# A change to a kernel

A Trainium2 kernel in Tile. Each change is traced through the code before it is run; then its result is given, and at the end why.

## The inputs

From the reference program:

~~~python
D_MODEL = 2048
BATCH = 1
SEQ = 256
DEPTH = 1
MEM_LEN = 256
HEAD_DIM = 128
CONV_WIDTH = D_MODEL // 2
ATTN_WIDTH = D_MODEL - CONV_WIDTH
N_ATTN_HEADS = ATTN_WIDTH // HEAD_DIM
CONV_KERNEL = 31
MOBA_BLOCK = 256
MOBA_TOPK = 3
MOBA_Q_CHUNK = 16
N_XATTN_HEADS = 4
XATTN_HEAD_DIM = 128
XATTN_WIDTH = N_XATTN_HEADS * XATTN_HEAD_DIM
D_FF = 5632
ROPE_THETA = 10000.0
RMS_EPS = 1e-6
LN_EPS = 1e-5
FFN_RES_SCALE = 0.5
IN_PROJ_WIDTH = 2 * CONV_WIDTH + 3 * ATTN_WIDTH
NEG_INF = -1e30
kernel_name = 'hybrid_conformer_moba_macaron_layer'
_drawn_inputs = setup_inputs
def setup_inputs(seed: int = 0) -> dict:
    key = jax.random.key(seed)
    ks = jax.random.split(key, 26)
    L = DEPTH
    def w(k, shape, fan_in):
        return jax.random.normal(k, shape, jnp.float32) * (fan_in ** -0.5)
    def gain(k, n):
        return 1.0 + 0.05 * jax.random.normal(k, (L, n), jnp.float32)
    def small(k, shape):
        return 0.02 * jax.random.normal(k, shape, jnp.float32)
    return {
        'x': jax.random.normal(ks[0], (BATCH, SEQ, D_MODEL), jnp.float32),
        'mem': jax.random.normal(ks[1], (BATCH, MEM_LEN, D_MODEL), jnp.float32),
        'ffn1_pre_g': gain(ks[2], D_MODEL),
        'ffn1_w_gu': w(ks[3], (L, D_MODEL, 2 * D_FF), D_MODEL),
        'ffn1_w_down': w(ks[4], (L, D_FF, D_MODEL), D_FF),
        'ffn1_post_g': gain(ks[5], D_MODEL),
        'mix_pre_g': gain(ks[6], D_MODEL),
        'w_in': w(ks[7], (L, D_MODEL, IN_PROJ_WIDTH), D_MODEL),
        'conv_w_dw': w(ks[8], (L, CONV_KERNEL, CONV_WIDTH), CONV_KERNEL),
        'conv_b_dw': small(ks[9], (L, CONV_WIDTH)),
        'conv_ln_g': gain(ks[10], CONV_WIDTH),
        'conv_ln_b': small(ks[11], (L, CONV_WIDTH)),
        'w_out': w(ks[12], (L, CONV_WIDTH + ATTN_WIDTH, D_MODEL), CONV_WIDTH + ATTN_WIDTH),
        'mix_post_g': gain(ks[13], D_MODEL),
        'xattn_pre_g': gain(ks[14], D_MODEL),
        'mem_g': gain(ks[15], D_MODEL),
        'xattn_w_q': w(ks[16], (L, D_MODEL, XATTN_WIDTH), D_MODEL),
        'xattn_w_kv': w(ks[17], (L, D_MODEL, 2 * XATTN_WIDTH), D_MODEL),
        'xattn_w_o': w(ks[18], (L, XATTN_WIDTH, D_MODEL), XATTN_WIDTH),
        'xattn_post_g': gain(ks[19], D_MODEL),
        'ffn2_pre_g': gain(ks[20], D_MODEL),
        'ffn2_w_gu': w(ks[21], (L, D_MODEL, 2 * D_FF), D_MODEL),
        'ffn2_w_down': w(ks[22], (L, D_FF, D_MODEL), D_FF),
        'ffn2_post_g': gain(ks[23], D_MODEL),
    }
def setup_inputs(seed=0):
    import zlib
    import numpy as np
    out = dict(_drawn_inputs(seed))
    spreads = {}
    factors = {'conv_ln_b': 4.165, 'ffn2_pre_g': 2.994, 'ffn2_post_g': 4.301}
    for name, (base, spread) in spreads.items():
        noise = np.random.default_rng([zlib.crc32(name.encode()), seed]).standard_normal(out[name].shape)
        drawn = base * np.exp(spread * noise) if base else spread * noise
        out[name] = __import__('jax').numpy.asarray(drawn.astype(out[name].dtype))
    for name, factor in factors.items():
        out[name] = (out[name] * factor).astype(out[name].dtype)
    return out
~~~

## The kernel

This version passes the check below. Parts that the changes do not touch are left out, as marked.

~~~python
from collections import deque
from contextlib import ExitStack
import concourse.bass as bass
import concourse.tile as tile
from concourse import mybir
from concourse._compat import with_exitstack
F32 = mybir.dt.float32
F32R = mybir.dt.float32r
AF = mybir.ActivationFunctionType
ALU = mybir.AluOpType
AX = mybir.AxisListType
P = 128
S = 256
D = 2048
KT = D // P
DFF = 5632
NG = DFF // 512
KF = DFF // P
TAPS = 31
HEADS = 8
XH = 4
RMS_EPS = 1e-6
# ... lines 23 to 29 stand in the diff
M_COS, M_SIN, M_MASK, M_W = 0, 256, 512, 896
M_PROD = M_W + 8 * TAPS
S_G1, S_GM, S_GX, S_GMEM, S_G2 = 0, 16, 32, 48, 64
S_CW, S_CB, S_LG, S_LB = 80, 80 + 8 * TAPS, 88 + 8 * TAPS, 96 + 8 * TAPS
S_W = 104 + 8 * TAPS
class Background:
    def __init__(self):
        self.main = deque()
        self.dve = deque()
        self.pool = deque()
        self.credit = [0.0, 0.0, 0.0]
    def add(self, fn, dve=0.0, act=0.0, pool=0.0):
        self.main.append((fn, dve, act, pool))
    def cut(self):
        self.main.append(None)
    def spend(self, dve, act, pool):
        for n, c in enumerate((dve, act, pool)):
            self.credit[n] -= c
    def step(self):
        self.credit = [min(c + d, d) for c, d in zip(self.credit, (STEP_DVE, STEP_ACT, STEP_POOL))]
        while self.main:
            p = self.main.popleft()
            if p is None:
                break
            p[0]()
            self.spend(*p[1:])
        while self.dve and self.credit[0] > 0:
            self.dve.popleft()()
            self.spend(0.4, 0.0, 0.0)
        while self.pool and self.credit[1] > 0 and self.credit[2] > 0:
            self.pool.popleft()()
            self.spend(0.0, 0.4, 0.7)
# ... lines 62 to 71 left out
class Weights:
    def __init__(self, nc, pool, chunk, sm):
        self.nc, self.pool, self.chunk, self.sm = nc, pool, chunk, sm
        self.entries = []
        self.raw, self.hi, self.lo = {}, {}, {}
        self.n_raw = self.n_hi = self.n_lo = self.pos = 0
        self.marks = []
        self.limit = None
    def add(self, src, gains=None, key=None):
        self.entries.append((src, gains, key))
    def load(self, upto):
        while self.n_raw < min(upto + 1, len(self.entries)):
            t = self.pool.tile([P, 1024], F32, name="raw", bufs=RAW)
            self.nc.sync.dma_start(t, self.entries[self.n_raw][0])
            self.raw[self.n_raw] = t
            self.n_raw += 1
    def parts(self, i):
        gains = self.entries[i][1]
        if gains is None:
            return [(slice(0, 1024), None)]
        n = 1024 // len(gains)
        return [(slice(e * n, (e + 1) * n), self.sm[:, g:g + 1]) for e, g in enumerate(gains)]
    def split_hi(self, upto):
        while self.n_hi < min(upto + 1, len(self.entries)):
# ... lines 96 to 104 left out
                self.hi[key] = self.pool.tile([P, 1024], F32R, name="hi", bufs=HI)
# ... lines 106 to 118 left out
                self.lo[key] = self.pool.tile([P, 1024], F32R, name="lo", bufs=LO)
# ... lines 120 to 128 left out
    def ahead(self, hi=None, lo=None):
        i = self.pos
        hi = HI - 1 if hi is None else hi
        lo = LO - 1 if lo is None else lo
# ... lines 133 to 148 left out
def layer_kernel(ctx: ExitStack, tc: tile.TileContext, x, mem, eye, consts, smalls, post_g,
                 f1_gu, f1_down, w_in, w_out, x_q, x_k, x_v, x_o, f2_gu, f2_down, out):
    nc = tc.nc
    cp = ctx.enter_context(tc.tile_pool(name="cp", bufs=1))
    wp = ctx.enter_context(tc.tile_pool(name="wp", bufs=3))
    ap = ctx.enter_context(tc.tile_pool(name="ap", bufs=1))
    pp = ctx.enter_context(tc.tile_pool(name="pp", bufs=8, space=bass.MemoryType.PSUM))
    ctx.enter_context(tc.manual_schedule())
    bg = Background()
    def bank():
        return pp.tile([P, 512], F32, name="ps")
    def tmp():
        return ap.tile([P, 512], F32, name="tmp", bufs=TMP)
    def chunk(dt=F32R):
        if dt == F32R:
            return ap.tile([P, 4, 2, 256], F32R, tag="chunk", bufs=15, name="ck")
        return ap.tile([P, 2048], F32, tag="chunk", bufs=15, name="cf")
    def scal(n=1):
        return ap.tile([P, n], F32, name=f"scal{n}", bufs=10)
    def two(v):
        return v.rearrange("p (a b) -> p a b", a=2)
    def bc2(rb):
        return rb[:, None, :].to_broadcast([P, 2, 256])
    h = cp.tile([P, 2, D], F32, name="h")
# ... lines 173 to 185 stand in the diff
            for k in range(KT):
                W.add(gu[g, k], [gain + k])
        for hf in range(2):
            for k in range(KF):
                W.add(down[hf, k])
                extra(hf, k)
        W.mark()
    def kv_extra(half, hf, k, at):
        if hf == 1 and k in at:
            u = at.index(k)
            W.add(x_k[half, u], [S_GMEM + 4 * u + e for e in range(4)], ("k", half, u))
    add_ffn(f1_gu, f1_down, S_G1, lambda hf, k: kv_extra(0, hf, k, KV_AT1))
    for g in (0, 1, 3, 2, 4):
        for k in range(KT):
            W.add(w_in[g, k], [S_GM + k])
    for hf in range(2):
        for k in range(KT):
            W.add(w_out[hf, k])
            kv_extra(1, hf, k, KV_AT2)
    W.mark()
    for u in range(8):
        W.add(x_q[u], [S_GX + 2 * u, S_GX + 2 * u + 1])
    for u in range(8):
        W.add(x_v[u // 4, u % 4], [S_GMEM + 4 * (u % 4) + e for e in range(4)])
# ... lines 210 to 214 left out
    def step(mm, k):
        W.ahead()
        hi, lo = W.take()
        mm(k, hi, lo)
        bg.step()
    def rsqrt_of(ssq, n, eps_col, scale):
        s1 = ssq
        if n > 1:
            s1 = scal()
            nc.vector.reduce_sum(s1, ssq, axis=AX.X)
        s2 = scal()
        nc.scalar.activation(s2, s1, AF.Sqrt, bias=eps[:, eps_col:eps_col + 1], scale=scale)
        r = scal()
        nc.vector.reciprocal(r, s2)
        return r
    def transposes(src):
        ps = bank()
        for i in range(4):
            nc.tensor.transpose(ps[:, i * P:(i + 1) * P], src[:, i * P:(i + 1) * P], ident)
        return ps.rearrange("p (k s) -> p k s", k=4)
    def square_sum(src, dst):
        junk = tmp()
        nc.scalar.activation(junk[:, :src.shape[-1]], src, AF.Square, accum_out=dst)
    def make_hi(hi, src):
# ... lines 239 to 253 stand in the diff
            self.xT = [None] * 4
            self.ps = {}
            self.ssq = [scal(4) for _ in range(2)]
        def tr(self, t, c):
            if self.xT[c] is None:
                self.xT[c] = chunk()
            self.ps[t, c] = transposes(self.src(t, c))
        def part(self, t, c, e):
            return self.xT[c][:, :, e, t * P:(t + 1) * P]
        def hi(self, t, c):
            make_hi(self.part(t, c, 0), self.ps[t, c])
        def lo(self, t, c):
            make_lo(self.part(t, c, 1), self.ps.pop((t, c)), self.part(t, c, 0))
        def sq(self, t, c):
# ... lines 268 to 275 stand in the diff
            for t in range(2):
                if before is not None:
                    bg.add(lambda t=t: before(t, c), dve=0.66)
                bg.add(lambda t=t: self.tr(t, c))
            bg.cut()
            for t in range(2):
# ... lines 282 to 299 stand in the diff
                             skip_group_check=True)
            nc.tensor.matmul(ps[:, o:o + 256], w, xk[:, 1, :], start=False, stop=False,
                             skip_group_check=True)
        for j, (ps, o) in enumerate(regions):
            nc.tensor.matmul(ps[:, o:o + 256], lo[:, j * P:(j + 1) * P], xk[:, 0, :],
                             start=False, stop=last, skip_group_check=True)
    def proj(pss, first, last, hi, lo, xk, t, n0=0):
        xh = xk[:, 0, t * P:(t + 1) * P]
        xl = xk[:, 1, t * P:(t + 1) * P]
        cols = [slice((n0 + n) * 512, (n0 + n + 1) * 512) for n in range(len(pss))]
        for ps, c in zip(pss, cols):
            nc.tensor.matmul(ps, xh, hi[:, c], start=first, stop=False)
        for ps, c in zip(pss, cols):
            nc.tensor.matmul(ps, xl, hi[:, c], start=False, stop=False)
        for ps, c in zip(pss, cols):
            nc.tensor.matmul(ps, xh, lo[:, c], start=False, stop=last)
# ... lines 316 to 326 stand in the diff
        def cols(self, t, c):
            if self.fg[c // 2] is None:
                self.fg[c // 2] = ap.tile([P, 2, 1024], F32, tag="fg", bufs=2, name="fg")
            return self.fg[c // 2][:, t, (c % 2) * 512:(c % 2 + 1) * 512]
        def gain(self, t, c, ps):
# ... lines 332 to 339 stand in the diff
    def down(nk, lhs, post, hook=None, tail=TAIL):
        for hf in range(2):
            pss = [[bank() for _ in range(2)] for _ in range(2)]
            held = []
            def mm(k, hi, lo):
                if hf == 1 and k >= nk - tail:
                    held.append((k, hi, lo))
                    return
                for t in range(2):
                    proj(pss[t], k == 0, k == nk - 1, hi, lo, lhs(k), t)
            for k in range(nk):
                if hf == 1 and k == nk - tail - 2:
                    W.limit = W.marks.pop(0)
                    warm_sqrt()
                step(mm, k)
                if hook is not None:
                    hook(hf, k)
            if hf == 0:
                for t in range(2):
                    for n in range(2):
                        bg.add(lambda t=t, n=n, ps=pss[t][n]: post.gain(t, n, ps), dve=0.6)
                        bg.add(lambda t=t, n=n, ps=pss[t][n]: post.square(t, n, ps), act=0.6)
                    bg.cut()
        bg.flush()
        for t in range(2):
            for n in range(2):
# ... lines 366 to 392 stand in the diff
        rows.hi(1, 0)
        post.update(1, 1)
        rows.lo(1, 0)
        rows.hi(0, 1)
        rows.lo(0, 1)
        W.ahead(0, 0)
        fill()
        rows.tr(1, 1)
        rows.hi(1, 1)
        rows.lo(1, 1)
        W.ahead(1, 1)
# ... lines 404 to 414 stand in the diff
            bg.add(lambda c=c: rows.tr(1, c))
# ... lines 416 to 448 stand in the diff
        nm, ss, r = scal(2), scal(2), scal(2)
        def peak():
            for t in range(2):
                nc.vector.reduce_max(nm[:, t:t + 1], srcs[t], axis=AX.X, negate=True)
            for t in range(2):
                nc.scalar.activation(dsts[t], srcs[t], AF.Exp, bias=nm[:, t:t + 1], accum_out=ss[:, t:t + 1])
        def scale():
            nc.vector.reciprocal(r, ss)
# ... lines 457 to 466 left out
        for _ in range(3):
# ... lines 468 to 472 left out
    def kv_k(half):
        box = []
        def piece(u):
            if u == 0:
                box.append(bank())
            ps = box[0]
            hi, lo = W.held(("k", half, u))
            for e in range(4):
                k = 4 * u + e
                proj_T([(ps, 0), (ps, 256)], k == 0, k == KT - 1, hi[:, e * 256:], lo[:, e * 256:],
                       mem_rows[0].x(k))
            if u == 3:
                nc.vector.tensor_tensor(kT[half], two(ps), bc2(mem_rows[0].rb), ALU.mult)
        return [lambda u=u: piece(u) for u in range(4)]
    rows = Rows(h_rows)
    for c in range(4):
# ... lines 489 to 498 stand in the diff
    rows.queue_norm()
    def ffn1_hook(hf, k):
# ... lines 501 to 507 stand in the diff
    mx = chunk(F32)
    nc.scalar.dma_start(mx[:, 0:M_W], consts)
    cosr = mx[:, M_COS:M_COS + 256]
    sinr = mx[:, M_SIN:M_SIN + 256]
    mask = mx[:, M_MASK:M_MASK + 384]
    whalf = mx[:, M_W:M_W + 8 * TAPS]
    def tables():
        nc.vector.tensor_tensor(cosr, cosr, rows.rb, ALU.mult)
        nc.vector.tensor_tensor(sinr, sinr, rows.rb, ALU.mult)
        nc.vector.tensor_scalar(whalf, sm[:, S_CW:S_CW + 8 * TAPS], 0.5, None, ALU.mult)
    bg.add(tables, dve=1.0)
    bg.cut()
    yv = ap.tile([P, 2048], F32, tag="fg", bufs=2, name="yv").rearrange("p (c s) -> p c s", c=8)
    cv = ap.tile([P, 2048], F32, tag="fg", bufs=2, name="cv").rearrange("p (c s) -> p c s", c=8)
    def tap_dve(ct, s):
        w = whalf[:, ct * TAPS + TAPS - 1 - s:ct * TAPS + TAPS - s]
        if s == 0:
            nc.vector.tensor_scalar(cv[:, ct, :], yv[:, ct, :], w,
                                    sm[:, S_CB + ct:S_CB + ct + 1], ALU.mult, ALU.add)
        else:
            nc.vector.scalar_tensor_tensor(cv[:, ct, s:], yv[:, ct, :S - s], w, cv[:, ct, s:],
                                           ALU.mult, ALU.add)
    def tap_pool(ct, s):
        w = whalf[:, ct * TAPS + TAPS - 1 - s:ct * TAPS + TAPS - s]
        if s == 0:
            nc.scalar.activation(cv[:, ct, :], yv[:, ct, :], AF.Identity, scale=w,
                                 bias=sm[:, S_CB + ct:S_CB + ct + 1])
        else:
            pr = mx[:, M_PROD + (s % 3) * 256:M_PROD + (s % 3 + 1) * 256]
            nc.scalar.activation(pr[:, :S - s], yv[:, ct, :S - s], AF.Copy, scale=w)
            nc.gpsimd.tensor_tensor(cv[:, ct, s:], cv[:, ct, s:], pr[:, :S - s], ALU.add)
    def in_group():
        pss = [bank() for _ in range(4)]
        def mm(k, hi, lo):
            proj_T(regions_of(pss), k == 0, k == KT - 1, hi, lo, rows.x(k))
        for k in range(KT):
# ... lines 544 to 561 stand in the diff
                for s in range(TAPS):
# ... lines 563 to 570 stand in the diff
                nc.scalar.copy(sw[0][0:64], pss[i][64:128])
                nc.scalar.copy(sw[0][64:128], pss[i][0:64])
            def turn(i=i, sw=sw):
# ... lines 574 to 583 stand in the diff
    qk = []
    def attn_stages(hh):
        g, j = hh // 4, hh % 4
        o = (hh % 2) * 512
        kk = 8 + hh
        st = {}
# ... lines 590 to 604 left out
        def scale():
# ... lines 606 to 615 left out
        def values():
# ... lines 617 to 621 left out
            hi_, lo_ = (cT[kk // 4][:, kk % 4, e, :] for e in range(2))
            make_hi(hi_, o_[:, :256])
            make_lo(lo_, o_[:, :256], hi_)
        return [(scores, 0, 0), (soft, 1.3, 0.9), (scale, 0.7, 0), (turn, 0, 0.6), (values, 0.4, 0.4)]
    def queue_heads(heads):
        stages = [attn_stages(hh) for hh in heads]
        for n in range(len(stages) + 4):
            for i in range(len(stages)):
                if 0 <= n - i < 5:
                    fn, d, a = stages[i][n - i]
# ... lines 632 to 660 stand in the diff
            nc.vector.tensor_tensor(cc, cc, bc2(rv), ALU.mult)
            for e in range(2):
                ct = 2 * i + e
# ... lines 664 to 679 stand in the diff
            bg.add(lambda i=i: act(i), dve=0.6, act=0.9)
            bg.cut()
    def split_conv():
        def first():
            cT[0:2] = [chunk(), chunk()]
        def hi(i):
            c = slice(2 * (i % 2), 2 * (i % 2) + 2)
            make_hi(cT[i // 2][:, c, 0, :], cv[:, 2 * i:2 * i + 2, :])
        def lo(i):
            c = slice(2 * (i % 2), 2 * (i % 2) + 2)
            make_lo(cT[i // 2][:, c, 1, :], cv[:, 2 * i:2 * i + 2, :], cT[i // 2][:, c, 0, :])
        bg.add(first)
        for i in range(4):
            bg.add(lambda i=i: hi(i), act=0.6)
            bg.add(lambda i=i: lo(i), dve=0.6)
            bg.cut()
    queue_glu(0, in_group())
# ... lines 697 to 703 stand in the diff
            proj(vps[t], k == 0, k == KT - 1, hi, lo, rows.x(k), t)
    normed = False
    for k in range(KT):
        step(mm_v, k)
        if not normed and (k == 10 or not (bg.dve or bg.pool)):
            bg.flush_taps()
            queue_ln()
            normed = True
    vm = chunk(F32).rearrange("p (t c) -> p t c", t=2)
    for t in range(2):
        for n in range(2):
            bg.add(lambda t=t, n=n: nc.vector.tensor_scalar(vm[:, t, n * 512:(n + 1) * 512], vps[t][n],
                                                            rows.rs[t], None, ALU.mult), dve=0.6)
        bg.cut()
    queue_heads(range(4))
    for _ in range(2):
        bg.cut()
    split_conv()
# ... lines 722 to 730 stand in the diff
    kT[1] = two(xa[:, 0:512])
    qx = xa[:, 512:1536]
    boundary(post, last, rows, kv_k(1))
    qps = [bank() for _ in range(2)]
# ... lines 735 to 767 left out
    for n in range(XH + 3):
        for i in range(XH):
            if 0 <= n - i < 4:
                fn, d, a = xs[i][n - i]
                bg.add(fn, dve=d, act=a)
        bg.cut()
    vps = [bank() for _ in range(2)]
    vx = chunk(F32)[:, 0:1024].rearrange("p (c t n) -> p c t n", c=2, t=2)
    def mm_xv(u, hi, lo):
        for e in range(4):
            k = 4 * (u % 4) + e
            xk = mem_rows[0].x(k)
# ... lines 780 to 786 left out
    def v_out(c):
        for t in range(2):
            nc.vector.tensor_scalar(vx[:, c, t], vps[c][:, t * 256:(t + 1) * 256], mem_rows[0].rs[t], None,
                                    ALU.mult)
    for u in range(8):
        step(mm_xv, u)
        if u == 3:
            v_out(0)
    v_out(1)
# ... lines 796 to 802 stand in the diff
            nc.tensor.matmul(o_[:, :256], vx[:, hh // 2, t, (hh % 2) * P:(hh % 2 + 1) * P],
                             pxT[:, hh * 512 + t * 256:hh * 512 + (t + 1) * 256], start=t == 0, stop=t == 1)
        make_hi(oT[:, hh, 0, :], o_[:, :256])
        make_lo(oT[:, hh, 1, :], o_[:, :256], oT[:, hh, 0, :])
    for hh in range(XH):
        x_values(hh)
    W.ahead(2, 2)
    wo = [W.held(("o", u)) for u in range(8)]
    ps0 = [bank() for _ in range(4)]
    for hf in range(2):
        for k in range(XH):
            proj(ps0[2 * hf:2 * hf + 2], k == 0, k == XH - 1, *wo[4 * hf + k], oT[:, k], 0)
    W.ahead()
    rows = Rows(h_rows)
# ... lines 817 to 822 stand in the diff
        post.update(0, c)
    for c in range(4):
        ps1.append(bank())
        for k in range(XH):
            proj([ps1[c]], k == 0, k == XH - 1, *wo[4 * (c // 2) + k], oT[:, k], 1, c % 2)
        if c == 2:
            rows.tr(0, 0)
            rows.tr(0, 1)
# ... lines 831 to 836 stand in the diff
    post.square(1, 3, ps1[3])
    post.rstd(1)
    post.update(1, 0)
    post.gain(1, 3, ps1[3])
    rows.tr(1, 0)
    rows.hi(1, 0)
    rows.lo(1, 0)
    post.update(1, 1)
    bg.add(lambda: rows.tr(1, 1))
# ... lines 846 to 872 stand in the diff
        return np.asarray(g).reshape(-1, P).T
    def gu(w):
        return w.reshape(KT, P, 2, NG, 512).transpose(3, 0, 1, 2, 4).reshape(NG, KT, P, 1024)
    def halves(w, nk):
        return w.reshape(nk, P, 2, 1024).transpose(2, 0, 1, 3)
    def quads(w):
        return w.reshape(4, 4, P, 2, 256).transpose(3, 0, 2, 1, 4).reshape(2, 4, P, 1024)
# ... lines 880 to 886 left out
    mask[:, 0:P] = mask[:, 256:] = np.where(np.arange(P)[None, :] <= np.arange(P)[:, None], 0.0, -1e30)
    consts = np.concatenate([np.concatenate([cos, cos]),
                             np.concatenate([-sin, sin]), mask], axis=1).astype(np.float32)
    cw = w["conv_w_dw"][0].reshape(TAPS, 8, P).transpose(2, 1, 0).reshape(P, 8 * TAPS)
    smalls = np.concatenate([cols(w["ffn1_pre_g"][0]), cols(w["mix_pre_g"][0]), cols(w["xattn_pre_g"][0]),
                             cols(w["mem_g"][0]), cols(w["ffn2_pre_g"][0]), cw, cols(w["conv_b_dw"][0]),
                             cols(w["conv_ln_g"][0]), cols(w["conv_ln_b"][0])], axis=1)
    post = np.concatenate([w["ffn1_post_g"], w["mix_post_g"], w["xattn_post_g"], w["ffn2_post_g"]], axis=0)
    wi = w["w_in"][0].reshape(KT, P, 5, 1024)
    a, g, q, k, v = (wi[:, :, n] for n in range(5))
    w_in = np.stack([np.concatenate([a[..., :512], g[..., :512]], -1),
                     np.concatenate([a[..., 512:], g[..., 512:]], -1), v,
                     np.concatenate([q[..., :512], k[..., :512]], -1),
                     np.concatenate([q[..., 512:], k[..., 512:]], -1)])
    kv = w["xattn_w_kv"][0]
    return [("x", w["x"][0]), ("mem", w["mem"][0]), ("eye", np.eye(P, dtype=np.float32)), ("consts", consts), ("smalls", smalls), ("post_g", post),
            ("f1_gu", gu(w["ffn1_w_gu"][0])), ("f1_down", halves(w["ffn1_w_down"][0], KF)),
            ("w_in", w_in), ("w_out", halves(w["w_out"][0], KT)),
            ("x_q", pairs(w["xattn_w_q"][0])), ("x_k", quads(kv[:, :512])), ("x_v", quads(kv[:, 512:])),
            ("x_o", halves(w["xattn_w_o"][0], XH)),
            ("f2_gu", gu(w["ffn2_w_gu"][0])), ("f2_down", halves(w["ffn2_w_down"][0], KF))]
def kernel(**inputs):
# ... lines 909 to 915 left out
    for name, a in _arrange(inputs):
        a = np.ascontiguousarray(a)
        arrays[f"in_{name}_dram"] = a
        args.append(nc.dram_tensor(f"in_{name}_dram", a.shape, _mybir.dt.from_np(a.dtype),
                                   kind="ExternalInput").ap())
    args.append(nc.dram_tensor("out_0_dram", (1, S, D), F32, kind="ExternalOutput").ap())
# ... lines 922 to 925 left out
~~~

## The check

Each version is built for the chip and then run in the instruction-level simulator with its race detector on. The run must end, and the outputs must be finite and agree with the reference within bounds. A version can fail by a data race, a semaphore race, a deadlock, NaN or inf, wrong values, a read of memory that it has not written, or a refusal by the build. The simulator fills memory that was never written with NaN and refuses most reads of bytes that still belong to an earlier tile. Tile gives a tile its slot at its first write; tiles of one tag take their slots in the order in which the code first writes them, while other ready work may be reordered; a deadlock over slots is found when the kernel is built. The race detector takes semaphore waits and drains, with what follows from them, as order. Queue order serves between TensorE's matmuls and transposes, except in the row-tile case below; on another engine it does not order a compute instruction's write after an earlier compute instruction's read, whatever the distance. It also counts as data races, when nothing orders them, two engines on one PSUM bank and 32-partition quadrant, reads included; two matmuls from different row tiles of one tiling mode into one bank and quadrant; and two Pool instructions in which different Q7 cores both read or both write the same 16 partitions, the cores being counted from each operand's start partition. A wait on an engine's compute instruction covers its earlier compute instructions. Most reads of SBUF or PSUM bytes last written under another tensor's name are refused, padding included.

## Change 1, to the kernel above

~~~diff
--- before.py
+++ after.py
@@ -23,7 +23,7 @@
 LN_EPS = 1e-5
 SCALE = 128.0 ** -0.5
 RAW, HI, LO, TMP = 4, 4, 3, 2
-STEP_DVE, STEP_ACT, STEP_POOL = 1.3, 1.4, 2.5
+STEP_DVE, STEP_ACT, STEP_POOL = 1.2, 1.3, 2.4
 TAIL = 3
 KV_AT1 = [36, 37, 38, 39]
 KV_AT2 = [6, 7, 8, 9]
@@ -173,13 +173,12 @@
     ident = cp.tile([P, P], F32, name="ident")
     nc.scalar.dma_start(ident, eye)
     sm = cp.tile([P, S_W], F32, name="sm")
-    nc.scalar.dma_start(sm, smalls)
+    nc.scalar.dma_start(sm[:, 0:S_CW], smalls[:, 0:S_CW])
     ones = cp.tile([P, P], F32, name="ones")
     nc.vector.memset(ones, 1.0)
-    eps = cp.tile([P, 3], F32, name="eps")
+    eps = cp.tile([P, 2], F32, name="eps")
     nc.vector.memset(eps[:, 0:1], RMS_EPS)
-    nc.vector.memset(eps[:, 1:2], 4.0 * RMS_EPS)
-    nc.vector.memset(eps[:, 2:3], LN_EPS)
+    nc.vector.memset(eps[:, 1:2], LN_EPS)
     W = Weights(nc, wp, chunk, sm)
     def add_ffn(gu, down, gain, extra):
         for g in range(NG):
@@ -239,15 +238,6 @@
         nc.scalar.activation(hi, src, AF.Copy)
     def make_lo(lo, src, hi):
         nc.vector.tensor_tensor(lo, src, hi.bitcast(F32), ALU.subtract)
-    def row_bcast(rs):
-        ps = bank()
-        for t in range(2):
-            dg = ap.tile([P, P], F32, name="dg", bufs=1)
-            nc.vector.tensor_scalar(dg, ident, rs[t], None, ALU.mult)
-            nc.tensor.matmul(ps[:, t * P:(t + 1) * P], ones, dg, start=True, stop=True)
-        rb = ap.tile([P, 256], F32, name="rb", bufs=2)
-        nc.scalar.copy(rb, ps[:, :256])
-        return rb
     class Rows:
         def __init__(self, src):
             self.src = src
@@ -268,8 +258,15 @@
             square_sum(self.src(t, c), self.ssq[t][:, c:c + 1])
         def rstd(self):
             self.rs = [rsqrt_of(self.ssq[t], 4, 0, 1.0 / D) for t in range(2)]
+        def diag(self):
+            self.dg = tmp()[:, 0:256]
+            for t in range(2):
+                nc.vector.tensor_scalar(self.dg[:, t * P:(t + 1) * P], ident, self.rs[t], None, ALU.mult)
         def bcast(self):
-            self.rb = row_bcast(self.rs)
+            ps = bank()
+            nc.tensor.matmul(ps[:, :256], ones, self.dg, start=True, stop=True)
+            self.rb = ap.tile([P, 256], F32, name="rb", bufs=2)
+            nc.scalar.copy(self.rb, ps[:, :256])
         def x(self, k):
             return self.xT[k // 4][:, k % 4]
         def queue_chunk(self, c, before=None):
@@ -282,18 +279,30 @@
                 bg.add(lambda t=t: self.hi(t, c), act=0.5)
                 bg.add(lambda t=t: self.lo(t, c), dve=0.6)
             bg.cut()
-        def queue_norm(self):
-            for c in range(4):
-                for t in range(2):
-                    bg.add(lambda t=t, c=c: self.sq(t, c), act=0.6)
+        def queue_sq(self, c):
+            for t in range(2):
+                bg.add(lambda t=t: self.sq(t, c), act=0.6)
+        def queue_norm(self, done=0):
+            for c in range(done, 4):
+                self.queue_sq(c)
                 bg.cut()
-            bg.add(self.rstd, dve=0.6, act=0.4)
-            bg.cut()
-            bg.add(self.bcast, dve=0.4, act=0.4)
+            bg.add(self.rstd, dve=0.4, act=0.4)
+            bg.add(self.diag, dve=0.4)
+            bg.cut()
+            bg.add(self.bcast, act=0.4)
             bg.cut()
     def h_rows(t, c):
         return h[:, t, c * 512:(c + 1) * 512]
-    def proj_T(regions, first, last, hi, lo, xk):
+    def proj_T(regions, first, last, hi, lo, xk, parts_first=False):
+        if parts_first:
+            for e in range(2):
+                for j, (ps, o) in enumerate(regions):
+                    nc.tensor.matmul(ps[:, o:o + 256], hi[:, j * P:(j + 1) * P], xk[:, e, :],
+                                     start=first and o == 0 and e == 0, stop=False, skip_group_check=True)
+            for j, (ps, o) in enumerate(regions):
+                nc.tensor.matmul(ps[:, o:o + 256], lo[:, j * P:(j + 1) * P], xk[:, 0, :],
+                                 start=False, stop=last, skip_group_check=True)
+            return
         for j, (ps, o) in enumerate(regions):
             w = hi[:, j * P:(j + 1) * P]
             nc.tensor.matmul(ps[:, o:o + 256], w, xk[:, 0, :], start=first and o == 0, stop=False,
@@ -316,11 +325,11 @@
     def regions_of(pss):
         return [(b, o) for b in pss for o in (0, 256)]
     class Post:
-        def __init__(self, row, eps_col, factor):
+        def __init__(self, row, factor):
             self.gb = chunk(F32)
             nc.scalar.dma_start(self.gb, bass.AP(tensor=post_g.tensor, offset=post_g.offset + row * D,
                                                  ap=[[0, P], [1, D]]))
-            self.eps_col, self.factor = eps_col, factor
+            self.factor = factor
             self.ssq = [scal(4) for _ in range(2)]
             self.fg = [None, None]
             self.rs = [None, None]
@@ -332,8 +341,16 @@
             nc.vector.tensor_tensor(self.cols(t, c), ps, self.gb[:, c * 512:(c + 1) * 512], ALU.mult)
         def square(self, t, c, ps):
             square_sum(ps, self.ssq[t][:, c:c + 1])
+        def early(self, t):
+            s1 = scal()
+            nc.vector.reduce_sum(s1, self.ssq[t][:, 0:3], axis=AX.X)
+            self.bias = scal()
+            nc.vector.tensor_scalar(self.bias, s1, self.factor / D, self.factor * RMS_EPS, ALU.mult, ALU.add)
         def rstd(self, t):
-            self.rs[t] = rsqrt_of(self.ssq[t], 4, self.eps_col, self.factor / D)
+            s2 = scal()
+            nc.scalar.activation(s2, self.ssq[t][:, 3:4], AF.Sqrt, bias=self.bias, scale=self.factor / D)
+            self.rs[t] = scal()
+            nc.vector.reciprocal(self.rs[t], s2)
         def update(self, t, c):
             nc.vector.scalar_tensor_tensor(h_rows(t, c), self.cols(t, c), self.rs[t], h_rows(t, c),
                                            ALU.mult, ALU.add)
@@ -366,27 +383,31 @@
                 for k, hi, lo in held:
                     proj([pss[t][n]], k == 0, k == nk - 1, hi, lo, lhs(k), t, n)
         W.limit = None
-        for n in range(2):
-            post.square(0, 2 + n, pss[0][n])
-            post.gain(0, 2 + n, pss[0][n])
+        post.square(0, 2, pss[0][0])
+        post.gain(0, 2, pss[0][0])
+        post.early(0)
+        post.square(0, 3, pss[0][1])
         post.rstd(0)
+        post.gain(0, 3, pss[0][1])
         return pss[1]
     def boundary(post, last, rows, fillers):
         fillers = deque(fillers)
         def fill():
             if fillers:
                 fillers.popleft()()
-        for c in range(4):
-            post.update(0, c)
-        for n in range(2):
-            post.square(1, 2 + n, last[n])
-            post.gain(1, 2 + n, last[n])
+        post.square(1, 2, last[0])
+        post.update(0, 0)
+        post.gain(1, 2, last[0])
+        post.early(1)
+        post.update(0, 1)
+        post.square(1, 3, last[1])
         post.rstd(1)
         fill()
         for c in range(2):
             rows.tr(0, c)
         rows.hi(0, 0)
         post.update(1, 0)
+        post.gain(1, 3, last[1])
         rows.lo(0, 0)
         fill()
         rows.tr(1, 0)
@@ -404,11 +425,13 @@
         while fillers:
             fill()
         queue_rest(post, rows)
-    def queue_rest(post, rows):
+    def queue_rest(post, rows, early=False):
         for c in (2, 3):
-            if (0, c) not in rows.ps:
-                bg.add(lambda c=c: rows.tr(0, c))
+            if not early:
+                bg.add(lambda c=c: post.update(0, c), dve=0.7)
+            bg.add(lambda c=c: rows.tr(0, c))
             bg.add(lambda c=c: post.update(1, c), dve=0.7)
+            rows.queue_sq(c - 2)
             bg.cut()
             bg.add(lambda c=c: rows.hi(0, c), act=0.5)
             bg.add(lambda c=c: rows.lo(0, c), dve=0.6)
@@ -416,33 +439,40 @@
             bg.cut()
             bg.add(lambda c=c: rows.hi(1, c), act=0.5)
             bg.add(lambda c=c: rows.lo(1, c), dve=0.6)
-        rows.queue_norm()
+        rows.queue_sq(2)
+        bg.cut()
+        rows.queue_norm(3)
     def warm_sqrt():
         nc.scalar.activation(scal(), eps[:, 0:1], AF.Sqrt)
+    def queue_gate(G, U, rows, hi_, lo_):
+        box = []
+        def gate():
+            box.append(tmp())
+            nc.vector.tensor_tensor(two(box[0]), two(G), bc2(rows.rb), ALU.mult)
+            nc.scalar.activation(box[0], box[0], AF.Silu)
+        def product():
+            s = box[0]
+            nc.vector.tensor_tensor(s, U, s, ALU.mult)
+            nc.vector.tensor_tensor(two(s), two(s), bc2(rows.rb), ALU.mult)
+            make_hi(hi_, two(s))
+        bg.add(gate, dve=0.6, act=0.5)
+        bg.cut()
+        bg.add(product, dve=1.2, act=0.5)
+        bg.cut()
+        bg.add(lambda: make_lo(lo_, two(box[0]), hi_), dve=0.6)
     def gate_up(rows):
         hT = []
         for g in range(NG):
             G = [bank() for _ in range(2)]
             U = [bank() for _ in range(2)]
             def mm(k, hi, lo):
-                proj_T(regions_of(G + U), k == 0, k == KT - 1, hi, lo, rows.x(k))
+                proj_T(regions_of(G + U), k == 0, k == KT - 1, hi, lo, rows.x(k), g == 0 and k == 0)
             for k in range(KT):
                 step(mm, k)
             ck = chunk()
             hT.append(ck)
             for i in range(2):
-                s = tmp()
-                hi_ = ck[:, 2 * i:2 * i + 2, 0, :]
-                lo_ = ck[:, 2 * i:2 * i + 2, 1, :]
-                bg.add(lambda s=s, p=G[i]: nc.vector.tensor_tensor(two(s), two(p), bc2(rows.rb), ALU.mult),
-                       dve=0.6)
-                bg.add(lambda s=s: nc.scalar.activation(s, s, AF.Silu), act=0.5)
-                bg.cut()
-                bg.add(lambda s=s, p=U[i]: nc.vector.tensor_tensor(s, p, s, ALU.mult), dve=0.6)
-                bg.add(lambda s=s: nc.vector.tensor_tensor(two(s), two(s), bc2(rows.rb), ALU.mult), dve=0.6)
-                bg.add(lambda s=s, o=hi_: make_hi(o, two(s)), act=0.5)
-                bg.cut()
-                bg.add(lambda s=s, o=lo_, q=hi_: make_lo(o, two(s), q), dve=0.6)
+                queue_gate(G[i], U[i], rows, ck[:, 2 * i:2 * i + 2, 0, :], ck[:, 2 * i:2 * i + 2, 1, :])
             bg.cut()
         return hT
     def softmax(srcs, dsts, d):
@@ -489,10 +519,12 @@
         for t in range(2):
             nc.sync.dma_start(h_rows(t, c), x[t * P:(t + 1) * P, c * 512:(c + 1) * 512])
         W.load(c)
+    nc.scalar.dma_start(sm[:, S_CW:S_W], smalls[:, S_CW:S_W])
     for t in range(2):
         rows.tr(t, 0)
+    rows.hi(0, 0)
+    nc.vector.tensor_copy(rows.part(1, 0, 0), rows.ps[1, 0])
     for t in range(2):
-        rows.hi(t, 0)
         rows.lo(t, 0)
     for c in range(1, 4):
         rows.queue_chunk(c)
@@ -501,7 +533,7 @@
         if hf == 1 and k == 8:
             mem_prep()
     hT = gate_up(rows)
-    post = Post(0, 1, 4.0)
+    post = Post(0, 4.0)
     last = down(KF, lambda k: hT[k // 4][:, k % 4], post, ffn1_hook)
     rows = Rows(h_rows)
     boundary(post, last, rows, kv_k(0))
@@ -544,18 +576,20 @@
             step(mm, k)
         return pss
     def queue_glu(g, pss):
-        ss = [tmp() for _ in range(2)]
+        ss = [None, None]
+        def gate(i):
+            ss[i] = tmp()
+            nc.vector.tensor_tensor(two(ss[i]), two(pss[2 + i]), bc2(rows.rb), ALU.mult)
+            nc.scalar.activation(ss[i], ss[i], AF.Tanh, scale=0.5)
+        def product(i):
+            c0 = 4 * g + 2 * i
+            nc.vector.scalar_tensor_tensor(ss[i], ss[i], 1.0, pss[i], ALU.add, ALU.mult)
+            nc.gpsimd.tensor_tensor(yv[:, c0:c0 + 2, :], two(ss[i]), bc2(rows.rb), ALU.mult)
         for i in range(2):
-            bg.add(lambda i=i: nc.vector.tensor_tensor(two(ss[i]), two(pss[2 + i]), bc2(rows.rb), ALU.mult),
-                   dve=0.6)
-            bg.add(lambda i=i: nc.scalar.activation(ss[i], ss[i], AF.Tanh, scale=0.5), act=0.5)
+            bg.add(lambda i=i: gate(i), dve=0.6, act=0.5)
         bg.cut()
         for i in range(2):
-            c0 = 4 * g + 2 * i
-            bg.add(lambda i=i: nc.vector.scalar_tensor_tensor(ss[i], ss[i], 1.0, pss[i], ALU.add, ALU.mult),
-                   dve=0.7)
-            bg.add(lambda i=i, c0=c0: nc.gpsimd.tensor_tensor(yv[:, c0:c0 + 2, :], two(ss[i]), bc2(rows.rb),
-                                                              ALU.mult), pool=1.2)
+            bg.add(lambda i=i: product(i), dve=0.7, pool=1.2)
         bg.cut()
         def taps():
             for i in range(2):
@@ -563,8 +597,8 @@
                     bg.dve.append(lambda a=4 * g + 2 * i, b=s: tap_dve(a, b))
                     bg.pool.append(lambda a=4 * g + 2 * i + 1, b=s: tap_pool(a, b))
         bg.add(taps)
-    def queue_rope(pss, dst):
-        for i in range(4):
+    def queue_rope(pss, dst, on_dve):
+        for n, i in enumerate((0, 2, 1, 3)):
             sw = [None]
             def swap(i=i, sw=sw):
                 sw[0] = tmp()
@@ -574,10 +608,10 @@
                 d = dst[:, i * 512:(i + 1) * 512]
                 nc.vector.tensor_tensor(two(d), two(pss[i]), bc2(cosr), ALU.mult)
                 nc.gpsimd.tensor_tensor(two(sw[0]), two(sw[0]), bc2(sinr), ALU.mult)
-                nc.gpsimd.tensor_tensor(d, d, sw[0], ALU.add)
+                (nc.vector if on_dve else nc.gpsimd).tensor_tensor(d, d, sw[0], ALU.add)
             bg.add(swap, act=1.1)
             bg.add(turn, dve=0.6, pool=2.4)
-            if i % 2:
+            if n % 2:
                 bg.cut()
     cT = [None] * 4
     att = []
@@ -632,29 +666,33 @@
                     bg.add(fn, dve=d, act=a)
             bg.cut()
     def queue_ln():
-        mean = mx[:, M_PROD:M_PROD + 256]
-        sd = mx[:, M_PROD + 256:M_PROD + 512]
-        rv = mx[:, M_PROD + 512:M_PROD + 768]
+        mean = mx[:, M_PROD + 512:M_PROD + 768]
+        sd = mx[:, M_PROD:M_PROD + 256]
+        rv = mx[:, M_PROD + 256:M_PROD + 512]
         st = {}
+        acc = mx[:, M_PROD:M_PROD + 512]
         def sums():
+            nc.gpsimd.tensor_tensor(two(acc), cv[:, 0:2, :], cv[:, 2:4, :], ALU.add)
+            for i in (4, 6):
+                nc.gpsimd.tensor_tensor(two(acc), two(acc), cv[:, i:i + 2, :], ALU.add)
+        def means():
             st["m"] = mps = bank()
-            for ct in range(8):
-                nc.tensor.matmul(mps[:, :256], ones, cv[:, ct, :], start=ct == 0, stop=ct == 7)
-        def means():
-            nc.vector.tensor_scalar(mean, st["m"][:, :256], 1.0 / 1024, None, ALU.mult)
+            for e in range(2):
+                nc.tensor.matmul(mps[:, :256], ones, acc[:, e * 256:(e + 1) * 256], start=e == 0, stop=e == 1)
+            nc.vector.tensor_scalar(mean, mps[:, :256], 1.0 / 1024, None, ALU.mult)
         def center(i):
             cc = cv[:, 2 * i:2 * i + 2, :]
             nc.vector.tensor_tensor(cc, cc, bc2(mean), ALU.subtract)
-            st[i] = tmp()
+            st[i] = acc if i == 0 else tmp()
             nc.scalar.activation(two(st[i]), cc, AF.Square)
-        def squares(i):
-            if i == 0:
-                st["v"] = bank()
+            if i:
+                nc.gpsimd.tensor_tensor(acc, acc, st[i], ALU.add)
+        def squares():
+            st["v"] = bank()
             for e in range(2):
-                nc.tensor.matmul(st["v"][:, :256], ones, two(st[i])[:, e, :], start=i == 0 and e == 0,
-                                 stop=i == 3 and e == 1)
+                nc.tensor.matmul(st["v"][:, :256], ones, acc[:, e * 256:(e + 1) * 256], start=e == 0, stop=e == 1)
         def spread():
-            nc.scalar.activation(sd, st["v"][:, :256], AF.Sqrt, bias=eps[:, 2:3], scale=1.0 / 1024)
+            nc.scalar.activation(sd, st["v"][:, :256], AF.Sqrt, bias=eps[:, 1:2], scale=1.0 / 1024)
             nc.vector.reciprocal(rv, sd)
         def act(i):
             cc = cv[:, 2 * i:2 * i + 2, :]
@@ -664,16 +702,17 @@
                 nc.scalar.activation(cv[:, ct, :], cv[:, ct, :], AF.Silu,
                                      scale=sm[:, S_LG + ct:S_LG + ct + 1],
                                      bias=sm[:, S_LB + ct:S_LB + ct + 1])
-        bg.add(sums)
+        bg.add(sums, pool=3.7)
+        bg.cut()
         bg.cut()
         bg.add(means, dve=0.3)
+        bg.cut()
         for i in range(4):
             bg.add(lambda i=i: center(i), dve=0.6, act=0.6)
             if i % 2:
                 bg.cut()
-                for e in (i - 1, i):
-                    bg.add(lambda e=e: squares(e))
-        bg.cut()
+        bg.cut()
+        bg.add(squares)
         bg.add(spread, dve=1.7, act=0.4)
         bg.cut()
         for i in range(4):
@@ -697,7 +736,7 @@
     queue_glu(1, in_group())
     pss = in_group()
     qk.append(chunk(F32))
-    queue_rope(pss, qk[0])
+    queue_rope(pss, qk[0], False)
     vps = [[bank() for _ in range(2)] for _ in range(2)]
     def mm_v(k, hi, lo):
         for t in range(2):
@@ -722,9 +761,10 @@
     pss = in_group()
     bg.flush()
     qk.append(chunk(F32))
-    queue_rope(pss, qk[1])
+    queue_rope(pss, qk[1], True)
+    bg.cut()
     queue_heads(range(4, 8))
-    post = Post(1, 0, 1.0)
+    post = Post(1, 1.0)
     last = down(KT, lambda k: cT[k // 4][:, k % 4], post)
     rows = Rows(h_rows)
     xa = chunk(F32)
@@ -796,7 +836,7 @@
     bg.flush()
     warm_sqrt()
     oT = chunk()
-    post = Post(2, 0, 1.0)
+    post = Post(2, 1.0)
     def x_values(hh):
         o_ = bank()
         for t in range(2):
@@ -817,6 +857,8 @@
     for c in range(4):
         post.square(0, c, ps0[c])
         post.gain(0, c, ps0[c])
+        if c == 2:
+            post.early(0)
     post.rstd(0)
     ps1 = []
     for c in range(4):
@@ -831,6 +873,7 @@
     for c in range(3):
         post.square(1, c, ps1[c])
         post.gain(1, c, ps1[c])
+    post.early(1)
     for c in range(2):
         rows.hi(0, c)
         rows.lo(0, c)
@@ -846,27 +889,38 @@
     bg.cut()
     bg.add(lambda: rows.hi(1, 1), act=0.5)
     bg.add(lambda: rows.lo(1, 1), dve=0.6)
-    queue_rest(post, rows)
+    queue_rest(post, rows, True)
     hT = gate_up(rows)
-    post = Post(3, 1, 4.0)
+    post = Post(3, 4.0)
     last = down(KF, lambda k: hT[k // 4][:, k % 4], post)
     def store(t, c, eng):
         eng.dma_start(out[0, t * P:(t + 1) * P, c * 512:(c + 1) * 512], h_rows(t, c))
-    for c in range(4):
-        post.update(0, c)
-        store(0, c, nc.sync)
-    for n in range(2):
-        post.square(1, 2 + n, last[n])
-        if n == 0:
-            post.gain(1, 2, last[0])
+    def update_pool(t, c):
+        v = tmp()
+        nc.scalar.activation(v, post.cols(t, c), AF.Copy, scale=post.rs[t])
+        nc.gpsimd.tensor_tensor(h_rows(t, c), h_rows(t, c), v, ALU.add)
+    post.square(1, 2, last[0])
+    update_pool(0, 0)
+    store(0, 0, nc.sync)
+    post.update(0, 1)
+    store(0, 1, nc.sync)
+    post.gain(1, 2, last[0])
+    post.early(1)
+    post.update(0, 2)
+    store(0, 2, nc.sync)
+    post.square(1, 3, last[1])
     post.rstd(1)
-    for c in range(2):
-        post.update(1, c)
-        store(1, c, nc.sync)
+    update_pool(0, 3)
+    store(0, 3, nc.sync)
     post.gain(1, 3, last[1])
-    for c in (2, 3):
-        post.update(1, c)
-        store(1, c, nc.scalar)
+    post.update(1, 3)
+    store(1, 3, nc.scalar)
+    post.update(1, 2)
+    store(1, 2, nc.sync)
+    post.update(1, 1)
+    store(1, 1, nc.scalar)
+    update_pool(1, 0)
+    store(1, 0, nc.sync)
 def _arrange(i):
     import numpy as np
     def cols(g):
~~~

### Trace

1. Hunks in order.
- `STEP_*` drops to 1.2, 1.3, 2.4, which changes the pacing of queued taps.
- `sm` is loaded by two DMAs split at `S_CW`. `eps` shrinks to two columns.
- `row_bcast` goes. `diag` writes a `tmp`, and `bcast` uses one matmul and the `rb` tag.
- `queue_sq`/`queue_norm(done)`: the squares may be queued earlier.
- `proj_T` gets `parts_first`.
- `Post` loses `eps_col` and gains `early`, with `self.bias`.
- `down`/`boundary`/`queue_rest`: post operations are reordered.
- `queue_gate`, `queue_glu`: `tmp` is now taken inside the queued function.
- Start: one `hi` moves to Vector.
- `queue_rope`: order 0, 2, 1, 3, and the final add on Vector or Pool.
- `queue_ln`: Pool sums into `acc`, new slices of `mx`, more cuts, PSUM banks taken later.
- A cut before the second `queue_heads`. Cross-attention uses `early`. The final stores are reordered, with `update_pool`.

2. `eps`: the uses are `eps_col` 0 in `Rows.rstd`, `eps[:, 1:2]` in `spread`, and column 0 in `warm_sqrt`. Column 1 now holds `LN_EPS`. Column 2 is no longer read in the printed lines. Closed.

3. `diag` then `bcast`: `self.dg` is one of two `tmp` slots, written at both halves by `tensor_scalar`. The matmul reads all 256 columns in the next step. Nothing between them in `queue_norm` takes a `tmp`. `ones.T @ diag` over 256 columns gives the same row broadcast, and the write covers `ps[:, :256]` with `start=True`. Closed.

4. `early`: does the statistic still include eps? `bias = s1*factor/D + factor*RMS_EPS`, then `Sqrt(scale*ssq3 + bias)` with scale `factor/D`. For factor 4 this is sqrt(4·(mean+eps)), the former value with `4.0 * RMS_EPS`. `ssq` columns 0, 1 are squared at `hf == 0` and flushed, column 2 before `early`, column 3 before `rstd`. `self.bias` for t=1 replaces the attribute only after `rstd(0)` was written, in `down` and in cross-attention alike. Values agree.

5. `boundary`: `update(0, 0)` and `update(0, 1)` come before `rows.tr(0, c)` for c in 0, 1. `update(0, 2)` and `update(0, 3)` move to `queue_rest` ahead of `tr(0, c)`. `gain(1, 3)` precedes `update(1, 3)`. With `early=True` the cross-attention path has updated all four t=0 chunks already. `queue_sq(0)` and `(1)` read chunks updated by the direct code; `queue_sq(2)` follows `update(1, 2)`. Each chunk is squared once, 3 by `queue_norm(3)`.

6. `proj_T` with `parts_first`: at e=0 the o=0 region has `start`, then o=256 of that bank follows with its bits cleared, so it overwrites; later parts add. The Trainium skill states exactly this overwrite for a second group at disjoint columns. Sound.

7. `queue_gate`: `tmp` taken in `gate`, last read in `lo`. `lo` of i=0 and `gate` of i=1 fall in one step, `lo` first. `queue_glu`: two gates take two slots and both products follow one step later. `queue_rope`: `swap`, `turn`, `swap`, `turn` releases in turn. Two slots suffice.

8. `queue_ln` values: `M_PROD` = 896 + 248 = 1144; `acc` is 1144..1656, `mean` 1656..1912, inside 2048. `acc` sums even channels in one half and odd in the other, and two matmuls add both. `sd` and `rv` overwrite `acc` only after the `squares` matmuls that feed them. Pool operands are all SBUF. Arithmetic holds.

9. `queue_ln` banks: is a bank always free? `pp` has 8. `vps` holds 4 from `mm_v` k=0 until the `vm` evacuations, which are queued after the LN items. `pss = in_group()` follows `split_conv()` directly and writes 4 more at its k=0. So an LN bank first written after that k=0 would be a ninth.

10. When is `queue_ln` called? At k == 10, or sooner if `bg.dve` and `bg.pool` are empty. The Vector taps number 124, at 0.4 each: 49.6. Adding glu(1) at 1.2 + 1.4 and rope at 2.4 gives 54.6, at 1.2 per step about 45 steps. Taps begin at step 3 of the second `in_group`; its 14 steps, 16 in the third group and 11 through k=10 make 41. So taps remain and the call is at k=10, after that `step`. Rope occupied two steps of `mm_v`, so `main` is empty by then.

11. The new queue: sums, cut, cut, means, cut, c0, c1, cut, c2, c3, cut, cut, squares, spread, cut, act0, cut, and so on. `step` pops until one `None`, so a lone cut uses a whole step.
- k=11: sums.
- k=12: nothing.
- k=13: means; bank m is written and read.
- k=14: c0, c1.
- k=15: c2, c3, cut.
- `in_group` k=0: its matmuls write all four `pss` banks, then `bg.step` pops the second cut only.
- `in_group` k=1: `squares` takes `st["v"] = bank()`.

12. At that point 4 `vps` + 4 `pss` fill the 8 banks. `vps[0]` is first read by the `vm` items behind spread and act0..act3, about five steps later. `pss` is read by rope after the group ends. The `squares` matmul waits for a bank; `spread` on Scalar waits for that matmul; `reciprocal(rv, sd)` on Vector waits for `spread`; the `vm` evacuations are issued on Vector behind it, and Vector is a strict FIFO in the Trainium skill. The cycle closes.

13. Did the old pacing avoid this? Old: k=11 sums, means, c0, c1; k=12 first squares (bank v), c2, c3; k=13 the last squares; k=14 spread. Bank v was finished before `in_group`. The three extra steps move it past. Could the scheduler hoist the `vm` reads? `tc.manual_schedule()` is entered, which points to code order being kept; if ready work were hoisted, the cycle would open. That is the remaining doubt.

14. The tail: `update_pool` reads `cols` through Scalar into a `tmp`, then Pool adds into `h`, all SBUF, and stores follow each update. `gain(1, 3)` precedes `update(1, 3)`. No fault appears there.

15. Weighing: values close everywhere; the one fault is the ninth PSUM bank in `squares` during the last `in_group`, set by counts that do not depend on timing. The forecast is a slot deadlock found at build.

Verdict before the run: it deadlocks (chance of passing: 22 in 100).

### Result

The version deadlocked.

~~~text
DeadlockException: Deadlock detected!
Tile ps_9935 (needed by I-9936, InstMatmult from kernel.py::693) is waiting for a slot of tag 'ps' (without tag= or offset=, a tile's tag is its name) of pool 'pp' (bufs=8); all of that tag's slots are held by ps_9431, ps_9432, ps_9433, ps_9434, ps_9871, ps_9872, ps_9873, ps_9874.
Tile raw_9944 (needed by I-9945, InstDMACopy from kernel.py::85) is waiting for a slot of tag 'raw' (without tag= or offset=, a tile's tag is its name) of pool 'wp' (bufs=4); all of that tag's slots are held by raw_9824, raw_9848, raw_9879, raw_9909.
If the tiles on a line above must be live at the same time, raise bufs= for their tag or give some of them another tag.
  line 976, in kernel: with _tile.TileContext(nc) as tc:
~~~

## Trying a fix

Steps 11 and 12 found it. I-9936, line 693, is the `squares` matmul; ps_9935 is `st["v"]`, with `vps` (ps_9431 to ps_9434) and `pss` (ps_9871 to ps_9874) as holders. raw_9944 is likely a consequence. A repair must emit `squares` and `spread` by k=15: two steps earlier.

~~~diff
--- before.py
+++ after.py
@@ -705,5 +705,4 @@
         bg.add(sums, pool=3.7)
         bg.cut()
-        bg.cut()
         bg.add(means, dve=0.3)
         bg.cut()
@@ -712,5 +711,4 @@
             if i % 2:
                 bg.cut()
-        bg.cut()
         bg.add(squares)
         bg.add(spread, dve=1.7, act=0.4)
~~~

Now k=11 emits `sums`, k=12 `means`, k=13 and k=14 the centers, k=15 `squares` and `spread`. The bank has its last reader emitted before `in_group` writes `pss`, so a ninth tile only waits for finished-order work. Values and the Pool sums stay. The `vm` evacuations come at k=4 and k=5, before the heads ask for banks. What remains is a later fault that the build stop hid. Chance of passing: 77 in 100.

The patched version passed the check.

The run confirms that dropping the two lone cuts ends the slot deadlock in the check; the patched version was not run on a chip. No run tested either deletion alone. The patch cures the fault and adds no order beyond need. It gives up one step of room for the Pool sums and one before the `squares` matmuls.

"A repair must emit" overstates: issuing the `vm` reads ahead of `squares` would free banks too.

## Why change 1 failed

A slot returns only after its tile's last access, for these eight banks the last reader, by the code. A tile first written while all eight are held therefore needs one of those readers to be able to run without it. Here the `vm` items were queued behind `spread` and four `act` steps, and `pss` is read only after its group, whose later matmuls follow `squares` on TensorE.

The kernel before the change queued `vm` equally late, but first wrote its variance bank at k=13 and issued its last read, in `spread`, at k=15, ahead of the group.

On a chip. The build stops while the instructions are being ordered, so no program exists and nothing reaches a chip.

The trace in hindsight. Steps 9 to 12 decided it, and they hold.

Step 13's old schedule is false by one step. The diff keeps a cut that already stood between `sums` and `means`, so the old order was k=11 `sums`; k=12 `means` and the first two centers; k=13 the first squares and the last two centers; k=14 the last squares; k=15 `spread`. Its "The three extra steps" is false as well: the change adds two cuts ahead of `spread`, one before `means` and one after it. `spread` slips two steps, from k=15 to the group's k=1. Because `squares` also moved behind the closing cut, bank v's first matmul slips four, from k=13, and its last matmul slips three, from k=14. Its conclusion that bank v was finished before `in_group` holds.

Step 13 left open whether the `vm` reads could be hoisted; the deadlock shows that they did not come ahead of the wait. Step 10 recounts correctly: 41 steps at 1.2 give 49.2 against 54.6, so the call falls at k=10. The patched version passed with the other hunks in place, so no second fault showed in the check.

To carry over. When cuts are added to a paced background queue, recount at which foreground step each queued piece first writes a PSUM bank, and check that the reads freeing held banks are not queued behind it.
